# A change to a kernel

A Trainium2 kernel in Tile. Each change is traced through the code before it is run; then its result is given, and at the end why.

## The inputs

From the reference program:

~~~python
D_MODEL = 1024
BATCH = 1
SEQ = 512
DEPTH = 1
N_META = 16
BLOCK_Q = 128
DIFF_HEADS = 8
DIFF_HEAD_DIM = 64
DIFF_V_DIM = 2 * DIFF_HEAD_DIM
DIFF_QK = DIFF_HEADS * 2 * DIFF_HEAD_DIM
DIFF_WIDTH = DIFF_HEADS * DIFF_V_DIM
SB_HEADS = 16
SB_HEAD_DIM = 64
SB_WIDTH = SB_HEADS * SB_HEAD_DIM
IN_SIZES = [DIFF_QK, DIFF_QK, DIFF_WIDTH, DIFF_WIDTH,
            SB_WIDTH, SB_WIDTH, SB_WIDTH, SB_WIDTH,
            D_MODEL, D_MODEL]
IN_OFFSETS = [int(v) for v in np.cumsum(IN_SIZES)[:-1]]
N_IN = int(sum(IN_SIZES))
DN_ALPHA = (2.0 * DEPTH) ** 0.25
DN_BETA = (8.0 * DEPTH) ** -0.25
LN_EPS = 1e-5
RMS_EPS = 1e-5
kernel_name = 'hybrid_diffattn_stickbreaking_gated_merge'
_drawn_inputs = setup_inputs
def setup_inputs(seed: int = 0) -> dict:
    key = jax.random.key(seed)
    ks = jax.random.split(key, 14)
    f32 = jnp.float32
    x = jax.random.normal(ks[0], (BATCH, SEQ, D_MODEL), f32)
    meta_tokens = jax.random.normal(ks[1], (N_META, D_MODEL), f32)
    emb_ln_g = 1.0 + 0.02 * jax.random.normal(ks[2], (D_MODEL,), f32)
    emb_ln_b = 0.02 * jax.random.normal(ks[3], (D_MODEL,), f32)
    col_scale = np.concatenate([np.full((n,), DN_BETA if i in (2, 6) else 1.0, np.float32)
                                for i, n in enumerate(IN_SIZES)])
    w_in = jax.random.normal(ks[4], (DEPTH, D_MODEL, N_IN), f32) * (D_MODEL ** -0.5) * jnp.asarray(col_scale)
    b_gate = 0.01 * jax.random.normal(ks[5], (DEPTH, 2, D_MODEL), f32)
    diff_lambda = 0.1 * jax.random.normal(ks[6], (DEPTH, 4, DIFF_HEAD_DIM), f32)
    diff_subln_g = 1.0 + 0.02 * jax.random.normal(ks[7], (DEPTH, DIFF_V_DIM), f32)
    w_br_diff = jax.random.normal(ks[8], (DEPTH, DIFF_WIDTH, D_MODEL), f32) * (DIFF_WIDTH ** -0.5) * DN_BETA
    w_br_sb = jax.random.normal(ks[9], (DEPTH, SB_WIDTH, D_MODEL), f32) * (SB_WIDTH ** -0.5) * DN_BETA
    w_out = jax.random.normal(ks[10], (DEPTH, D_MODEL, D_MODEL), f32) * (D_MODEL ** -0.5) * DN_BETA
    ln_g = 1.0 + 0.02 * jax.random.normal(ks[11], (DEPTH, D_MODEL), f32)
    ln_b = 0.02 * jax.random.normal(ks[12], (DEPTH, D_MODEL), f32)
    return {'x': x, 'meta_tokens': meta_tokens, 'emb_ln_g': emb_ln_g, 'emb_ln_b': emb_ln_b,
            'w_in': w_in, 'b_gate': b_gate, 'diff_lambda': diff_lambda, 'diff_subln_g': diff_subln_g,
            'w_br_diff': w_br_diff, 'w_br_sb': w_br_sb, 'w_out': w_out, 'ln_g': ln_g, 'ln_b': ln_b}
def setup_inputs(seed=0):
    import zlib
    import numpy as np
    out = dict(_drawn_inputs(seed))
    spreads = {}
    factors = {'meta_tokens': 4.293,
     'emb_ln_g': 2.765,
     'emb_ln_b': 2.734,
     'b_gate': 34.679,
     'diff_lambda': 5.519,
     'diff_subln_g': 34.807,
     'ln_g': 7.984,
     'ln_b': 8.168}
    for name, (base, spread) in spreads.items():
        noise = np.random.default_rng([zlib.crc32(name.encode()), seed]).standard_normal(out[name].shape)
        drawn = base * np.exp(spread * noise) if base else spread * noise
        out[name] = __import__('jax').numpy.asarray(drawn.astype(out[name].dtype))
    for name, factor in factors.items():
        out[name] = (out[name] * factor).astype(out[name].dtype)
    return out
~~~

## The kernel

This version passes the check below. Parts that the changes do not touch are left out, as marked.

~~~python
from contextlib import ExitStack
import concourse.bass as bass
import concourse.tile as tile
from concourse import mybir
from concourse.bass import ds, ts
from concourse.masks import make_identity
from concourse._compat import with_exitstack
F32 = mybir.dt.float32
F32R = mybir.dt.float32r
BF16 = mybir.dt.bfloat16
AF = mybir.ActivationFunctionType
ALU = mybir.AluOpType
PSUM = bass.MemoryType.PSUM
P = 128
D = 1024
KT = D // P
S = 512
M = 16
L = M + S
NB = S // P
H2 = L // 2
EPS = 1e-5
LAM_INIT = 0.8 - 0.6
DN_ALPHA = 2.0 ** 0.25
NKEY = [M + P * (i + 1) for i in range(NB)]
AOFF = [0, 256, 640, 1152]
AW = 1792
ZOFF = [0, 144, 416, 816]
ZW = 1344
COL = dict(qd=0, kd=1024, vd=2048, gd=3072, qs=4096, ks=5120, vs=6144, gs=7168, md=8192, ms=9216)
ORDERED = [mybir.EngineType.PE, mybir.EngineType.DVE, mybir.EngineType.Activation, mybir.EngineType.Pool]
WARM = 14
TD = (0.85, 11.0, 14.5)
QOFF = [0, 96, 224, 352, 480]
LO, HI = slice(0, 64), slice(64, 128)
@with_exitstack
def hybrid_block_kernel(ctx: ExitStack, tc: tile.TileContext, x, meta, emb_g, emb_b, w_in, b_gate,
                        diff_lambda, subln_g, w_br_d, w_br_s, w_out, ln_g, ln_b, out):
    nc = tc.nc
    v, s, g, pe = nc.vector, nc.scalar, nc.gpsimd, nc.tensor
# ... lines 41 to 44 left out
    const = ctx.enter_context(tc.tile_pool(name="const", bufs=1))
    hpool = ctx.enter_context(tc.tile_pool(name="hT", bufs=1))
    wpool = ctx.enter_context(tc.tile_pool(name="w", bufs=3))
    ypool = ctx.enter_context(tc.tile_pool(name="y", bufs=1))
    gpool = ctx.enter_context(tc.tile_pool(name="g", bufs=6))
    early = ExitStack()
    apool = early.enter_context(tc.tile_pool(name="a", bufs=3))
    pj = ctx.enter_context(tc.tile_pool(name="pj", bufs=3, space=PSUM))
    psc = ctx.enter_context(tc.tile_pool(name="psc", bufs=2, space=PSUM))
    ptp = ctx.enter_context(tc.tile_pool(name="ptp", bufs=2, space=PSUM))
    pav = ctx.enter_context(tc.tile_pool(name="pav", bufs=1, space=PSUM))
    UNITS = [("d", h) for h in range(8)] + [("s", p) for p in range(8)]
    seq = [("qd", 0), ("qd", 1), ("kd", 0), ("vd", 0)]
    for u, (kind, n) in enumerate(UNITS):
        if u + 1 < len(UNITS):
            seq += [(x + UNITS[u + 1][0], UNITS[u + 1][1]) for x in "kv"]
            if u + 2 < len(UNITS):
                seq.append(("q" + UNITS[u + 2][0], UNITS[u + 2][1]))
            if kind == "s":
                seq += [("gd", n), ("gs", n)]
    seq += [("gd", 7), ("md", 0), ("md", 1), ("md", 2), ("gs", 7)]
    seq += [("md", j) for j in range(3, 8)] + [("BD", p) for p in range(4)] + [("ms", j) for j in range(4)]
    seq += [x for p in range(4) for x in ([("BS", p), ("ms", 4 + p)] if p < 2 else [("ms", 6), ("ms", 7), ("BS", 2)]
                                          if p == 2 else [("BS", 3)])]
    items, names, loads = [], [], []
    for n, (kind, i) in enumerate(seq):
        if kind in ("BD", "BS"):
            w = w_br_d if kind == "BD" else w_br_s
            (a11, a12), (a21, a22) = [[w[:, ts(k, 4), ts(2 * i + m, P)] for k in range(2)] for m in range(2)]
            o = len(loads)
            loads += [(a11, None), (a21, a11), (a21, a22), (a12, None), (a22, None)]
            items += [o, o + 1, (o + 2, o), o + 3, o + 2, o + 4, (None, o + 3)]
        elif n < 4:
            items += [None, None]
        else:
            c = COL[kind] + i * P
            items += [len(loads), len(loads) + 1]
            loads += [(w_in[:, ts(k, 4), c:c + P], None) for k in range(2)]
        names += [(kind, i)] * (len(items) - len(names))
    for c in range(2):
        loads += [(w_out[:, k, ts(c, 512)], None) for k in range(KT)]
    WOUT = len(loads) - 2 * KT
    left = [0] * len(loads)
    for item in items:
        for l in item if isinstance(item, tuple) else [item]:
            if l is not None:
                left[l] += 1
    for l in range(WOUT, len(loads)):
        left[l] = 1
    raw0 = ypool.tile([P, 4, KT, P], F32, tag="ys", name="raw0")
    raws, split, adds = {}, [], []
    rings = {False: ("raw", 6, []), True: ("rawa", 4, [])}
    state = {"l": 0, "h": 0, "sum": None, "n": 0}
    pools = {False: wpool}
    def first_load(n):
        kind, i = seq[n]
        nc.sync.dma_start(raw0[:, n], w_in[:, :, ds(COL[kind] + i * P, P)])
    def fetch(most=99):
        while state["l"] < len(loads) and most:
            l = state["l"]
            src, more = loads[l]
            tag, bufs, log = rings[more is not None]
            if len(log) >= bufs and left[log[-bufs]] or (more is not None) not in pools:
                return
            raw = pools[more is not None].tile([P, 4, P], F32, tag=tag, name=tag, bufs=bufs)
            nc.sync.dma_start(raw if l < WOUT else raw.rearrange("p a b -> p (a b)"), src)
            if more is not None:
                adds.append((state["n"], l, more))
            raws[l] = raw
            log.append(l)
            state["l"] += 1
            most -= 1
    def add_up(now):
        while adds and (now is None or adds[0][0] <= now):
            _, l, more = adds.pop(0)
            g.dma_start(raws[l], more, accum_op=ALU.add)
    def hi(h):
        assert len(split) == h
        item = items[h]
        for l in item if isinstance(item, tuple) else [item]:
            assert l not in [l for _, l, _ in adds], "not added up yet"
        if item is None:
            raw = raw0[:, h // 2, ts(h % 2, 4)]
        elif isinstance(item, tuple):
            first, second = item
            one = state["sum"] if first is None else raws[first]
            raw = one if first is None else pools[True].tile([P, 4, P], F32, tag="sum", name="sum", bufs=2)
            v.tensor_tensor(raw, one, raws[second], op=ALU.add)
            for l in item:
                if l is not None:
                    left[l] -= 1
            state["sum"] = raw
        else:
            raw = raws[item]
        wh, wl = [wpool.tile([P, 4, P], F32R, tag=w, name=w, bufs=6) for w in ("wh", "wl")]
        split.append((raw, wh, wl))
        s.copy(wh, raw)
    def lo(h, eng=v):
        raw, wh, wl = split[h]
        eng.tensor_tensor(wl, raw, wh.bitcast(F32), op=ALU.subtract)
        if isinstance(items[h], int):
            left[items[h]] -= 1
    AHEAD = 4
    def prep(h):
        state["n"] += 1
        add_up(state["n"] - 1)
        if h < len(items):
            hi(h)
            lo(h)
        fetch()
    def take(kind, i, count=2):
        h = state["h"]
        assert names[h:h + count] == [(kind, i)] * count, (names[h:h + count], kind, i)
        state["h"] += count
        return h
    def follow(ins, other):
        tc.add_manual_dep(ins, other.name, mybir.DependencyInfo(mybir.DependencyClass.NoSync, mybir.DependencyReason.DATA),
                          reason="order")
    def keep_order(first, engines=ORDERED):
        before = {}
        for ins in nc.cur_bb.bb.instructions[first:]:
            if ins.engine in engines:
                if ins.engine in before:
                    follow(ins, before[ins.engine])
                before[ins.engine] = ins
    start = ExitStack()
    sp = start.enter_context(tc.tile_pool(name="start", bufs=1))
    rp = start.enter_context(tc.tile_pool(name="startr", bufs=2))
    rows = sp.tile([16, P], F32, name="rows")
# ... lines 174 to 176 left out
    xts = [sp.tile([P, D], F32, name=f"xt{i}") for i in range(NB)]
    xns = [sp.tile([P, D], F32, name=f"xn{i}") for i in range(NB)]
    mt = sp.tile([P, D], F32, name="mt")[:M]
    small = sp.tile([P, 512], F32, name="small")
    rows2, lamb = small[:17, :P], small[:, P:P + 256].rearrange("p (a d) -> p a d", a=4)
    for o in (ts(0, 512), ts(1, 512)):
        nc.sync.dma_start(xts[0][:, o], x[0, ts(0, P), o])
    nc.sync.dma_start(xts[1], x[0, ts(1, P), :])
    nc.sync.dma_start(mt, meta)
    first_load(0)
    nc.sync.dma_start(xts[2], x[0, ts(2, P), :])
    first_load(1)
    nc.sync.dma_start(xts[3], x[0, ts(3, P), :])
    first_load(2)
    nc.sync.dma_start(rows2[0:16], b_gate[0].rearrange("a (k p) -> (a k) p", p=P))
    nc.sync.dma_start(rows2[16:17], subln_g)
    first_load(3)
    nc.sync.dma_start(lamb, diff_lambda[0].rearrange("a d -> (a d)").partition_broadcast(P))
    fetch(4)
    idents = const.tile([P, 192], F32, name="idents")
# ... lines 197 to 199 left out
    negone = const.tile([P, 1], F32, name="negone")
    g.memset(negone, -1.0)
    neghalf = const.tile([P, 1], F32, name="neghalf")
    g.memset(neghalf, -0.5)
    epsr = const.tile([P, 1], F32, name="epsr")
    g.memset(epsr, EPS)
    ones = sp.tile([P, P], F32, name="ones")
    g.memset(ones, 1.0 / P)
    onesm = const.tile([P, P], F32R, name="onesm")
    v.tensor_copy(onesm, ones)
    cols = const.tile([P, 33], F32, name="cols")
    g08 = const.tile([P, 1], F32, name="g08")
    nlam = const.tile([P, 1], F32, name="nlam")
    xmv = const.tile([P, NB, 2], F32, name="xmv")
    xrs = const.tile([P, NB], F32, name="xrs")
    hTh = hpool.tile([P, KT, 48 + L], F32R, tag="hTh", name="hTh")[:, :, 48:]
    hTl = hpool.tile([P, KT, 48 + L], F32R, tag="hTl", name="hTl")[:, :, 48:]
    neg = const.tile([P, M + P], F32, name="neg")
    g.memset(neg, 0.0)
    g.affine_select(neg, neg, pattern=[[-1, M + P]], compare_op=ALU.is_gt, fill=-1e30, base=M, channel_multiplier=1)
    def rstd_of(pool, var, rs, n):
        e = pool.tile([P, 1], F32, tag="lne", name="lne")
        g.tensor_tensor(e[:n], var, epsr[:n], op=ALU.add)
        g.tensor_tensor(rs, e[:n], neghalf[:n], op=ALU.pow)
    first = len(nc.cur_bb.bb.instructions)
    warm = pj.tile([P, 512], F32, tag="pj", name="warm")[:, :P]
    def fill(count):
        for n in range(count):
            pe.matmul(warm, ident, ident, start=True, stop=True)
    fill(WARM)
    av0 = pav.tile([P, 512], F32, tag="av", name="cp")
    pe.transpose(av0[:, :16], rows, ident[:16, :16])
    mmv = sp.tile([M, 2], F32, name="mmv")
    mrs = sp.tile([M, 1], F32, name="mrs")
    mn = sp.tile([M, D], F32, name="mn")
    stt, nmr = {}, {}
    def stats(i, c):
        if c == 0:
            stt[i] = rp.tile([P, 2, 6], F32, tag="lnst", name="lnst", bufs=5)
        xt, n = (xts[i], P) if i < NB else (mt, M)
        v.bn_stats(stt[i][:n, c, :], xt[:, ts(c, 512)])
    def rstd(i, shift=False):
        mv, rs, n = (xmv[:, i, :], xrs[:, i:i + 1], P) if i < NB else (mmv, mrs, M)
        v.bn_aggr(mv, stt[i][:n])
        rstd_of(rp, mv[:, 1:2], rs, n)
        if shift:
            nmr[i] = rp.tile([P, 1], F32, tag="nmr", name="nmr")
            g.tensor_tensor(nmr[i], mv[:, 0:1], negone, op=ALU.mult)
            g.tensor_tensor(nmr[i], nmr[i], rs, op=ALU.mult)
    def norm_s(i, o):
        s.activation(xns[i][:, o], xts[i][:, o], AF.Identity, scale=xrs[:, i:i + 1], bias=nmr[i])
    def norm_v(i, o):
        v.tensor_scalar(xns[i][:, o], xts[i][:, o], xmv[:, i, 0:1], xrs[:, i:i + 1], op0=ALU.subtract, op1=ALU.mult)
    def turn(i, tps, ks=range(KT)):
        for k in ks:
            pe.transpose(tps[k // 2][:, ts(2 * (k % 2) + i % 2, P)], xns[i][:, ts(k, P)], ident)
    A0 = [[apool.tile([P, S], F32R, tag=f"A{c}", name=f"A{c}") for c in range(2)] for n in range(2)]
    HEADS = ((0, LO, HI), (1, HI, LO))
    def q_hi(n):
        for c, own, _ in HEADS:
            s.activation(A0[n][c][own], pss[n][own], AF.Copy, scale=0.125)
    def q_lo(n):
        for c, own, oth in HEADS:
            a = A0[n][c]
            v.scalar_tensor_tensor(a[oth], pss[n][own], 0.125, a[own].bitcast(F32), op0=ALU.mult, op1=ALU.subtract)
    def banks(*of):
        return [pool.tile([P, 512], F32, tag=tag, name="bank") for pool, tag in of]
    PJ, SC, TP, AV = (pj, "pj"), (psc, "sc"), (ptp, "tp"), (pav, "av")
# ... lines 268 to 270 left out
    hF = ypool.tile([P, KT, L], F32, tag="yd", name="hF")
# ... lines 272 to 274 left out
    def scaled(b, k, eng=s):
        o, i = hF[:, k, ds(M + P * b, P)], tps[b // 2][k // 2][:, ts(2 * (k % 2) + b % 2, P)]
        if eng is s:
            s.activation(o, i, AF.Identity, scale=cols[:, k:k + 1], bias=cols[:, 8 + k:9 + k])
        else:
            v.tensor_scalar(o, i, cols[:, k:k + 1], cols[:, 8 + k:9 + k], op0=ALU.mult, op1=ALU.add)
    def query(n, o, w, k):
        pe.matmul(pss[n][:, ds(o, w)], raw0[:, n, k, :], hF[:, k, ds(M + o, w)], start=(k == 0), stop=(k == KT - 1))
    HALF = slice(M, M + 256), slice(M + 256, L)
    def high(half, k, copy):
        copy(hTh[:, k, HALF[half]], hF[:, k, HALF[half]])
    def low(half, k):
        o = HALF[half]
        v.tensor_tensor(hTl[:, k, o], hF[:, k, o], hTh[:, k, o].bitcast(F32), op=ALU.subtract)
    def norms(i):
        norm_v(i, X0)
        norm_v(i, X1)
    def stat(i):
        stats(i, 0)
        stats(i, 1)
        rstd(i, shift=(i == 0))
    def norm0():
        norm_v(0, X0)
        norm_s(0, X1)
        s.copy(cols[:, :16], av0[:, :16])
    def mnorm():
        v.tensor_scalar(mn, mt, mmv[:, 0:1], mrs, op0=ALU.subtract, op1=ALU.mult)
    def mturn():
        nonlocal tm
        tm, = banks(TP)
        for j in range(KT):
            pe.transpose(tm[:, ts(j, M)], mn[:, ts(j, P)], ident[:M, :M])
        pe.transpose(tm[:, 128:145], rows2, ident[:17, :17])
    def meta():
        o = hF[:, :, :M]
        tmv = tm[:, :KT * M].rearrange("p (k m) -> p k m", k=KT)
        v.tensor_tensor(o, tmv, cols[:, 0:8].unsqueeze(2).to_broadcast([P, KT, M]), op=ALU.mult)
        v.tensor_tensor(o, o, cols[:, 8:16].unsqueeze(2).to_broadcast([P, KT, M]), op=ALU.add)
    def low_meta():
        v.tensor_tensor(hTl[:, :, :M], hF[:, :, :M], hTh[:, :, :M].bitcast(F32), op=ALU.subtract)
    def more_banks():
        tps[1] += banks(SC, SC, TP)
    lsum = sp.tile([P, 2], F32, name="lsum")
    lscr = sp.tile([P, 64], F32, name="lscr")
    lexp = sp.tile([P, 2], F32, name="lexp")
    def lam0():
        for c in range(2):
            v.tensor_tensor_reduce(lscr, lamb[:, 2 * c, :], lamb[:, 2 * c + 1, :], 1.0, 0.0, ALU.mult, ALU.add,
                                   lsum[:, c:c + 1])
    def lam1():
        s.activation(lexp, lsum, AF.Exp)
    def lam2():
        v.tensor_scalar(nlam, lexp[:, 1:2], lexp[:, 0:1], -LAM_INIT, op0=ALU.subtract, op1=ALU.add)
    steps = dict(a=scaled, d=lambda b, k: scaled(b, k, v), x=lambda b, k: query(0, P * b, P, k),
                 y=lambda h, k: query(1, 256 * h, 256, k), s=lambda h, k: high(h, k, s.copy),
                 h=lambda h, k: high(h, k, v.tensor_copy), l=low, N=norms, S=stat)
# ... lines 331 to 335 left out
    def order(text):
        for step in text.split():
            if step in words:
                words[step]()
            else:
                steps[step[0]](*map(int, step[1:]))
# ... lines 342 to 351 left out
    def then():
        q_hi(1)
        q_lo(1)
# ... lines 355 to 357 left out
    def proj_tok(res, kind, i):
        n = take(kind, i)
        ps = pj.tile([P, 512], F32, tag="pj", name="ps")
# ... lines 361 to 370 left out
    def proj_pos(res, kind, i):
        n = take(kind, i)
        for c in range(2):
            ps = pj.tile([P, 512], F32, tag="pj", name="ps")
# ... lines 375 to 386 left out
    def gate(n, j, y):
        res = []
        yield from proj_tok(res, "g" + n, j)
        sg = gpool.tile([P, S], F32, tag="sg", name="sg")
        s.activation(sg, res[0], AF.Sigmoid)
        v.tensor_tensor(sg, res[0], sg, op=ALU.mult)
        g.tensor_tensor(y[:, j, :], sg, y[:, j, :], op=ALU.mult)
        yield 0.64
    sm = {}
    def merge_gate(c, j, t=None):
        res = []
        yield from proj_tok(res, "m" + "ds"[c], j)
        if t is None:
            t = gpool.tile([P, S], F32, tag="sg", name=f"sm{c}")
        s.activation(t, res[0], AF.Sigmoid, bias=cols[:, 16 + 8 * c + j:17 + 8 * c + j])
        sm[c, j] = t
        yield 0.64
    def run(proj, steps=()):
        steps, now = sorted(steps, key=lambda x: x[0]), 0.0
        for part in proj:
            for dt in part:
                now += dt
                while steps and steps[0][0] <= now:
                    steps.pop(0)[1]()
        for _, step in steps:
            step()
    with tc.tile_pool(name="att", bufs=1) as ap:
        apads = []
        for n in range(2):
            a = ap.tile([P, AW], F32, name=f"apad{n}")
# ... lines 417 to 420 left out
        for n in ("d", 0, 1):
            tails[n] = (ap.tile([P, P], F32R, name=f"v4{n}"), ap.tile([P, 32], F32R, name=f"a4{n}"))
            for t in tails[n]:
                g.memset(t.bitcast(F32), 0.0)
        keys = [[ap.tile([P, 2, L], F32R, name=f"k{c}{n}") for c in range(2)] for n in range(2)]
# ... lines 426 to 428 left out
        def stage_q(unit, kind, n):
            res = []
            yield from proj_tok(res, "q" + kind, n)
            ps = res[0]
            A = [apool.tile([P, S], F32R, tag=f"A{c}", name=f"A{c}") for c in range(2)]
            for c, own, oth in ((0, LO, HI), (1, HI, LO)):
                s.activation(A[c][own], ps[own], AF.Copy, scale=0.125)
                v.scalar_tensor_tensor(A[c][oth], ps[own], 0.125, A[c][own].bitcast(F32), op0=ALU.mult,
                                       op1=ALU.subtract)
            unit["A"] = A
            yield 0.64
        def stage_k(unit, kind, n):
            pss = []
            proj = proj_pos(pss, "k" + kind, n)
            K = keys[n % 2]
# ... lines 444 to 453 left out
        def stage_v(unit, kind, n):
            pss = []
            proj = proj_pos(pss, "v" + kind, n)
            vT = ap.tile([P, L], F32, tag="vT", name="vT")
            for m in range(2):
                while len(pss) == m:
                    yield next(proj, 0.33)
                s.copy(vT[:, ts(m, H2)], pss[m][:, :H2])
            unit["vT"] = vT
        def values(unit, kind):
            vT = unit["vT"]
            tv = ptp.tile([P, 512], F32, tag="tp", name="tv")
# ... lines 466 to 468 left out
            V = [ap.tile([P, 4, P], F32R, tag=f"v{c}", name=f"V{c}") for c in range(2)]
            t4 = ptp.tile([P, 512], F32, tag="tp", name="t4")[:M, :P]
            pe.transpose(t4, vT[:, 512:528], ident)
            if kind == "d":
                s.copy(V[0][:, :3, :], tvv[:, :3, :])
                v.tensor_tensor(V[1][:, :3, :], tvv[:, :3, :], V[0][:, :3, :].bitcast(F32), op=ALU.subtract)
                vf = ap.tile([P, P], F32, tag="vf", name="vf")
# ... lines 476 to 491 left out
        def logits(A, K, i):
            nk, q = NKEY[i], A[:, ts(i, P)]
            if 2 * nk <= 512:
                ps = psc.tile([P, 512], F32, tag="sc", name="sc")
                pe.matmul(ps[:, :2 * nk].rearrange("p (a n) -> p a n", a=2), q, K[:, :, :nk], start=True, stop=True)
                yield ps, 0, nk, ps[:, nk:2 * nk]
                return
            for k0, n in [(0, nk)] if nk <= 512 else [(0, H2), (H2, H2)]:
                ps = psc.tile([P, 512], F32, tag="sc", name="sc")
                for m in range(2):
                    pe.matmul(ps[:, :n], q, K[:, m, k0:k0 + n], start=(m == 0), stop=(m == 1))
                yield ps, k0, n, None
        def with_lo(lo, b, t):
            if lo is None:
                return b
            v.tensor_tensor(t, lo, b, op=ALU.add)
            return t
        def transposed(ta, a, head):
            def full(t, o, i, j):
                pe.transpose(t[:, o:o + P], a[:, AOFF[i] + j * P:AOFF[i] + (j + 1) * P], ident)
            def strip(t, o, i, rot=True):
                c = AOFF[i] + (i + 1) * P
                pe.transpose(t[:, ds(o if rot else o - 96, P)], a[:, c:c + P], turned if rot else ident)
            def split(t, w, n, o=0):
                h = ap.tile([P, w], F32R, tag=f"ah{n}", name=f"ah{n}")
                l = ap.tile([P, w], F32R, tag=f"al{n}", name=f"al{n}")
                s.copy(h, t[:, o:o + w])
                v.tensor_tensor(l, t[:, o:o + w], h.bitcast(F32), op=ALU.subtract)
                return h, l
            def part0():
                t0 = ptp.tile([P, 512], F32, tag="tp", name="t0")
                for i in range(4):
                    full(t0, i * P, i, 0)
                ta[0] = split(t0, 512, 0)
            def part1():
                t1 = ptp.tile([P, 512], F32, tag="tp", name="t1")
                strip(t1, 0, 0)
                strip(t1, 416, 3, rot=False)
                for i in range(1, 4):
                    full(t1, 32 + (i - 1) * P, i, 1)
                ta[1] = split(t1, 416, 1)
                a4, t4 = tails[head][1], t1[:M, 416:448]
                s.copy(a4[:M], t4)
                if head == "d":
                    s.copy(a4[64:64 + M], t4)
                v.tensor_tensor(a4[32:32 + M], t4, a4[:M].bitcast(F32), op=ALU.subtract)
            def part2():
                t2 = ptp.tile([P, 512], F32, tag="tp", name="t2")
# ... lines 540 to 545 left out
                if head == "d":
                    ta[3] = ap.tile([P, 160], F32, tag="ah3", name="af3")
# ... lines 548 to 552 left out
        def d_scores(unit, h):
            K = unit["K"]
            A = unit["A"]
            bias = ap.tile([P, L], F32, tag="bias", name="bias", bufs=2)
# ... lines 557 to 563 left out
            E = [ap.tile([P, ZW], F32, tag=f"e{c}", name=f"e{c}", bufs=2) for c in range(2)]
            mn = ap.tile([P, NB, 2, 2], F32, tag="mn", name="mn", bufs=2)
            zs = ap.tile([P, NB, 2], F32, tag="zs", name="zs", bufs=2)
            rz = ap.tile([P, NB, 2], F32, tag="rz", name="rz", bufs=2)
# ... lines 568 to 590 left out
        def d_values(unit, ta):
            (vh, vl), vf = unit["V"]
            v4, a4 = tails["d"]
            av = pav.tile([P, 512], F32, tag="av", name="av")
# ... lines 595 to 605 left out
            sq = ap.tile([P, S], F32, tag="sq", name="sq")
            s.activation(sq, av, AF.Square)
            sqh = gpool.tile([P, S], F32R, tag="sg", name="sqh")
            sql = gpool.tile([P, S], F32R, tag="sg", name="sql")
# ... lines 610 to 612 left out
        def d_norm(unit, h):
            av, sq = unit["av"], unit["sq"]
            ms = ptp.tile([P, 512], F32, tag="tp", name="ms")
            pe.matmul(ms, onesm, sq[0], start=True, stop=False)
            pe.matmul(ms, onesm, sq[1], start=False, stop=True)
            r = ap.tile([P, S], F32, tag="sq", name="r")
            s.activation(r, ms, AF.Ln, bias=epsr)
            s.activation(r, r, AF.Exp, scale=-0.5)
            state["exp"] = nc.cur_bb.bb.instructions[-1]
            v.scalar_tensor_tensor(ydT[:, h, :], av, g08, r, op0=ALU.mult, op1=ALU.mult)
        def s_scores(unit, c):
            K = unit["K"]
            A = unit["A"]
            a = apads[c]
            sg = ap.tile([P, ZW], F32, tag="e0", name="sgm", bufs=2)
            om = ap.tile([P, ZW], F32, tag="e1", name="om", bufs=2)
            for i in reversed(range(NB)):
                nk, z0 = NKEY[i], ZOFF[i]
                for n, (ps, k0, use, lo) in enumerate(logits(A[c], K[c], i)):
# ... lines 632 to 639 left out
                    follow(nc.cur_bb.bb.instructions[-1], state["exp"])
                    s.activation(sg[:, o], ps[:, :use], AF.Sigmoid)
                rev = om[:, z0:z0 + nk][:, ::-1]
                v.tensor_tensor_scan(rev, rev, rev, 1.0, ALU.mult, ALU.min)
                v.tensor_tensor(a[:, ds(AOFF[i], nk - 1)], sg[:, ds(z0, nk - 1)], om[:, ds(z0 + 1, nk - 1)],
                                op=ALU.mult)
                yield
        def s_values(unit, c, p, ta):
            V = unit["V"]
            v4, a4 = tails[c]
            own, oth = ((LO, HI), (HI, LO))[c]
            av = pav.tile([P, 512], F32, tag="av", name="av")
            pe.matmul(av, V[c][:, 0, :], ta[0][0], start=True, stop=False)
            pe.matmul(av[:, QOFF[4]:], v4, a4, start=False, stop=False)
            for j in range(1, 4):
                o = av[:, QOFF[j]:]
                pe.matmul(o, V[c][:, j, :], ta[j][0], start=False, stop=False)
                pe.matmul(o, V[c][:, j, :], ta[j][1], start=False, stop=False)
            pe.matmul(av, V[c][:, 0, :], ta[0][1], start=False, stop=True)
            half = ap.tile([P, S], F32, tag="sq", name="half")
            s.copy(half[own], av[oth])
            v.tensor_tensor(ysT[own, p, :], av[own], half[own], op=ALU.add)
        def keys_values(unit, kind, n):
            return [stage_k(unit, kind, n), stage_v(unit, kind, n)]
        def spread(gen, t0, dt, count):
            return [(t0 + dt * m, lambda: next(gen)) for m in range(count)]
        units = [{} for _ in UNITS]
        for n in range(2):
            units[n]["A"] = A0[n]
        run([stage_k(units[0], *UNITS[0])], [(2.7, then)])
        for half in range(2):
            prep(8 + half)
        run([stage_v(units[0], *UNITS[0])])
        ydT = ypool.tile([P, 8, S], F32, tag="yd", name="ydT")
        ysT = ypool.tile([P, 8, S], F32, tag="ys", name="ysT")
        keep_order(first)
        pending = []
        for u, (kind, n) in enumerate(UNITS):
            unit = units[u]
            last = u + 1 == len(UNITS)
            proj = [] if last else keys_values(units[u + 1], *UNITS[u + 1])
            if u + 2 < len(UNITS):
                proj.append(stage_q(units[u + 2], *UNITS[u + 2]))
            steps = pending + [(0.6, lambda unit=unit: values(unit, kind))]
            pending = []
            if kind == "d":
                ta = {}
                steps += spread(d_scores(unit, n), 0.0, TD[0], 10)
                parts = transposed(ta, apads[n % 2], "d")
                steps += [(TD[1] + 0.7 * m, f) for m, f in enumerate(parts)]
                steps.append((TD[2], lambda: d_values(unit, ta)))
                pending = [(3.0 if n < 7 else 1.0, lambda unit=unit, n=n: d_norm(unit, n))]
            else:
                if n == 0:
                    for a in apads:
                        for i in range(NB):
                            g.memset(a[:, ds(AOFF[i] + NKEY[i] - 1, 1)], 0.0)
                if last:
                    proj += [gate("d", n, ydT), merge_gate(0, 0), merge_gate(0, 1), merge_gate(0, 2), gate("s", n, ysT)]
                else:
                    proj += [gate("d", n, ydT), gate("s", n, ysT)]
                for c in range(2):
                    ta = {}
                    steps += spread(s_scores(unit, c), 4.4 * c + (2.0 if n == 0 and c == 0 else 0.0), 0.85, 5)
                    parts = transposed(ta, apads[c], c)
                    steps += [(7.0 + 6.5 * c + 0.7 * m, f) for m, f in enumerate(parts)]
                    steps.append((10.5 + 6.5 * c, lambda c=c, ta=ta: s_values(unit, c, n, ta)))
            run(proj, steps)
    early.close()
    first = len(nc.cur_bb.bb.instructions)
    lp = ctx.enter_context(tc.tile_pool(name="late", bufs=1))
    lr = ctx.enter_context(tc.tile_pool(name="later", bufs=2))
    pools[True] = lp
    LEFT, RIGHT = ts(0, 256), ts(1, 256)
    def operands(y):
        gh, gl = [lp.tile([P, 7, 4, 256], F32R, tag=n, name=n) for n in ("gh", "gl")]
        def part(i):
            a, b = y[:, i, :], y[:, i + 4, :]
            t = [lp.tile([P, 256], F32, tag="tmp", name="t", bufs=8) for n in range(4)]
            v.tensor_tensor(t[0], a[:, LEFT], a[:, RIGHT], op=ALU.subtract)
            v.tensor_tensor(t[2], a[:, RIGHT], b[:, RIGHT], op=ALU.subtract)
            v.tensor_tensor(t[1], t[2], a[:, LEFT], op=ALU.subtract)
            v.tensor_tensor(t[3], t[1], b[:, LEFT], op=ALU.add)
            for n, src in enumerate((a[:, LEFT], b[:, LEFT], b[:, RIGHT], *t)):
                s.copy(gh[:, n, i, :], src)
                v.tensor_tensor(gl[:, n, i, :], src, gh[:, n, i, :].bitcast(F32), op=ALU.subtract)
        return (gh, gl), [lambda i=i: part(i) for i in range(4)]
    def pair(kind, p, G, t, done):
        h = take(kind, p, 7)
        gh, gl = G
        of = [(pj, "pj")] * 3 if p % 2 == 0 else [(psc, "sc"), (psc, "sc"), (ptp, "tp")]
        x, z, y = [pool.tile([P, 512], F32, tag=tag, name="q")[:, :256] for pool, tag in of]
        u, z7, w, c11, c22, c21 = [lp.tile([P, 256], F32, tag="tmp", name="t", bufs=8) for n in range(6)]
        def product(q, bank, n, start=True):
            prep(h + q + AHEAD)
            _, wh, wl = split[h + q]
            for k in range(4):
                for m, (a, b) in enumerate(((wh, gh), (wh, gl), (wl, gh))):
                    pe.matmul(bank, a[:, k, :], b[:, n, k, :], start=start and k == 0 and m == 0, stop=k == 3 and m == 2,
                              skip_group_check=not start)
                yield 0.35
        yield from product(0, x, 0)
        s.copy(u, x)
        yield from product(1, z, 5)
        s.copy(z7, z)
        yield from product(2, x, 4, False)
        s.copy(w, x)
        yield from product(3, y, 1)
        v.tensor_tensor(c11, y, u, op=ALU.add)
        yield from product(4, x, 3, False)
        v.tensor_tensor(c22, z7, x, op=ALU.subtract)
        v.tensor_tensor(t[0][:, LEFT], t[0][:, LEFT], c11, op=ALU.mult)
        v.tensor_tensor(t[1][:, RIGHT], t[1][:, RIGHT], c22, op=ALU.mult)
        yield from product(5, z, 6, False)
        v.tensor_tensor(c21, z, w, op=ALU.subtract)
        v.tensor_tensor(t[1][:, LEFT], t[1][:, LEFT], c21, op=ALU.mult)
        done(1)
        yield from product(6, x, 2, False)
        v.tensor_tensor(t[0][:, RIGHT], x, t[0][:, RIGHT], op=ALU.mult)
        done(0)
    MD = [sm[0, j] if j < 3 else lp.tile([P, S], F32, tag="td", name="td", bufs=5) for j in range(8)]
    G, parts = operands(ydT)
    run([merge_gate(0, j, MD[j]) for j in range(3, 8)], [(0.3 + 5.4 * i, f) for i, f in enumerate(parts)])
    for p in range(4):
        run([pair("BD", p, G, MD[2 * p:2 * p + 2], lambda m: None)])
    SS = ypool.tile([P, KT, S], F32, tag="yd", name="ss")
    G, parts = operands(ysT)
    run([merge_gate(1, j, SS[:, j, :]) for j in range(4)], [(0.3 + 4.8 * i, f) for i, f in enumerate(parts)])
    MH = [None] * KT
    ML = ypool.tile([P, KT, S], F32R, tag="ys", name="ml")
    def merged(j):
        t = SS[:, j, :]
        v.tensor_tensor(t, t, MD[j], op=ALU.add)
        pool, tag, bufs = (gpool, "sg", 6) if j < 3 else (lp, "td", 5)
        MH[j] = pool.tile([P, S], F32R, tag=tag, name="mh", bufs=bufs)
        s.copy(MH[j], t)
        v.tensor_tensor(ML[:, j, :], t, MH[j].bitcast(F32), op=ALU.subtract)
    def split_out(c, k):
        l = WOUT + c * KT + k
        raw = raws[l].rearrange("p a b -> p (a b)")
        s.copy(WO[c][0][:, k, :], raw)
        v.tensor_tensor(WO[c][1][:, k, :], raw, WO[c][0][:, k, :].bitcast(F32), op=ALU.subtract)
        left[l] -= 1
        fetch()
    for p in range(4):
        steps = []
        if p == 2:
            run([merge_gate(1, j, SS[:, j, :]) for j in (6, 7)])
        if p == 3:
            WO = [[hpool.tile([P, KT, 512], F32R, tag=f"hT{x}", name=f"wo0{x}") for x in "hl"]]
            steps = [(1.5 + 1.2 * k, lambda k=k: split_out(0, k)) for k in range(6)]
        run([pair("BS", p, G, [SS[:, 2 * p + m, :] for m in range(2)], lambda m, p=p: merged(2 * p + m))], steps)
        if p < 2:
            run([merge_gate(1, 4 + p, SS[:, 4 + p, :])])
    def half(tag, name):
        return wpool.tile([P, 4, P], F32, tag=tag, name=name, bufs=6).rearrange("p a b -> p (a b)")
    vec, hrs = {}, [[None, None] for t in range(NB)]
    def load_half(c):
        tag = ("wh", "wl")[c]
        for name, src in (("eg", emb_g), ("eb", emb_b)):
            vec[name, c] = half({"eg": "wh", "eb": "wl"}[name], name)
            nc.sync.dma_start(vec[name, c], src[ts(c, 512)].partition_broadcast(P))
        for t in range(NB):
            hrs[t][c] = half(tag, "hr")
            nc.sync.dma_start(hrs[t][c], x[0, ts(t, P), ts(c, 512)])
    def residual(t, c):
        hr = hrs[t][c]
        v.scalar_tensor_tensor(hr, hr, xmv[:, t, 0:1], vec["eg", c], op0=ALU.subtract, op1=ALU.mult)
        v.scalar_tensor_tensor(hr, hr, xrs[:, t:t + 1], vec["eb", c], op0=ALU.mult, op1=ALU.add)
    load_half(0)
    for k in range(6, KT):
        split_out(0, k)
    load_half(1)
    residual(0, 0)
    WO.append([lp.tile([P, KT, 512], F32R, tag=f"g{x}", name=f"wo1{x}") for x in "hl"])
    lgb = ypool.tile([P, 2, D], F32, tag="yd", name="lgb")
    nc.scalar.dma_start(lgb[:, 0, :], ln_g[0].partition_broadcast(P))
    nc.scalar.dma_start(lgb[:, 1, :], ln_b[0].partition_broadcast(P))
    sts = [lr.tile([P, 4, 6], F32, tag="fst", name="fst", bufs=4) for t in range(NB)]
    for c in range(2):
        for t in range(NB):
            st, final = sts[t], t == NB - 1
            for o, w in [(0, 256), (256, 256)] if final and c else [(0, 512)]:
                r, hr = ds(o, w), hrs[t][c]
                ps = pj.tile([P, 512], F32, tag="pj", name="pso")[:, :w]
                for n, k in enumerate((0, 1, 2, 3, 4, 5, 7, 6)):
                    mh, ml = MH[k][:, ts(t, P)], ML[:, k, ts(t, P)]
                    wh, wl = WO[c][0][:, k, r], WO[c][1][:, k, r]
                    pe.matmul(ps, mh, wh, start=(n == 0), stop=False)
                    pe.matmul(ps, mh, wl, start=False, stop=False)
                    pe.matmul(ps, ml, wh, start=False, stop=(n == KT - 1))
                v.scalar_tensor_tensor(hr[:, r], hr[:, r], DN_ALPHA, ps, op0=ALU.mult, op1=ALU.add)
                w = 256 if final else 512
                for n in range(o // w, 2 if final and not c else o // w + 1):
                    v.bn_stats(st[:, (512 // w) * c + n, :], hr[:, ts(n, w)])
            if c == 0:
                split_out(1, 2 * t)
                split_out(1, 2 * t + 1)
                if t + 1 < NB:
                    residual(t + 1, 0)
                residual(t, 1)
                continue
            mv = lr.tile([P, 2], F32, tag="fmv", name="fmv")
            rs = lr.tile([P, 1], F32, tag="frs", name="frs")
            v.bn_aggr(mv, st[:, :4 if final else 2])
            rstd_of(lr, mv[:, 1:2], rs, P)
            def shift(c, o, w):
                a = hrs[t][c][:, ds(o, w)]
                v.scalar_tensor_tensor(a, a, mv[:, 0:1], lgb[:, 0, ds(512 * c + o, w)], op0=ALU.subtract, op1=ALU.mult)
            def scale(c, o, w):
                a = hrs[t][c][:, ds(o, w)]
                v.scalar_tensor_tensor(a, a, rs, lgb[:, 1, ds(512 * c + o, w)], op0=ALU.mult, op1=ALU.add)
            shift(0, 0, 512)
            if final:
                a = hrs[t][1][:, 256:]
                shift(1, 256, 256)
                s.mul(a, a, rs)
                g.tensor_tensor(a, a, lgb[:, 1, 768:], op=ALU.add)
            scale(0, 0, 512)
            shift(1, 0, 256 if final else 512)
            scale(1, 0, 256 if final else 512)
            for h in range(2):
                nc.sync.dma_start(out[0, ts(t, P), ts(h, 512)], hrs[t][h])
    keep_order(first, ORDERED + [mybir.EngineType.SP])
_INS = ['x', 'meta_tokens', 'emb_ln_g', 'emb_ln_b', 'w_in', 'b_gate', 'diff_lambda', 'diff_subln_g', 'w_br_diff',
        'w_br_sb', 'w_out', 'ln_g', 'ln_b']
_OUTS = [((1, 512, 1024), 'float32')]
def kernel(**inputs):
# ... lines 868 to 874 left out
    for name in _INS:
        a = _np.ascontiguousarray(inputs[name])
        arrays[f"in_{name}_dram"] = a
        args.append(nc.dram_tensor(f"in_{name}_dram", a.shape, _mybir.dt.from_np(a.dtype), kind="ExternalInput").ap())
    for i, (shape, dtype) in enumerate(_OUTS):
        dt = _mybir.dt.from_np(_np.dtype(dtype))
        args.append(nc.dram_tensor(f"out_{i}_dram", shape, dt, kind="ExternalOutput").ap())
    with _tile.TileContext(nc, schedule_with_timeline_sim=True) as tc:
        hybrid_block_kernel(tc, *args)
    r = _run(nc, [arrays], core_ids=[0])
    got = tuple(r.results[0][f"out_{i}_dram"] for i in range(len(_OUTS)))
    return got[0]
~~~

## The check

Each version is built for the chip and then run in the instruction-level simulator with its race detector on. The run must end, and the outputs must be finite and agree with the reference within bounds. A version can fail by a data race, a semaphore race, a deadlock, NaN or inf, wrong values, a read of memory that it has not written, or a refusal by the build. The simulator fills memory that was never written with NaN and refuses most reads of bytes that still belong to an earlier tile. Tile gives a tile its slot at its first write; tiles of one tag take their slots in the order in which the code first writes them, while other ready work may be reordered; a deadlock over slots is found when the kernel is built.

## Change 1, to the kernel above

~~~diff
--- before.py
+++ after.py
@@ -63,9 +63,8 @@
             if kind == "s":
                 seq += [("gd", n), ("gs", n)]
     seq += [("gd", 7), ("md", 0), ("md", 1), ("md", 2), ("gs", 7)]
-    seq += [("md", j) for j in range(3, 8)] + [("BD", p) for p in range(4)] + [("ms", j) for j in range(4)]
-    seq += [x for p in range(4) for x in ([("BS", p), ("ms", 4 + p)] if p < 2 else [("ms", 6), ("ms", 7), ("BS", 2)]
-                                          if p == 2 else [("BS", 3)])]
+    seq += [("md", j) for j in range(3, 8)] + [("ms", 0), ("ms", 1)] + [("BD", p) for p in range(4)]
+    seq += [("ms", j) for j in range(2, 7)] + [("BS", p) for p in range(3)] + [("ms", 7), ("BS", 3)]
     items, names, loads = [], [], []
     for n, (kind, i) in enumerate(seq):
         if kind in ("BD", "BS"):
@@ -92,9 +91,9 @@
     for l in range(WOUT, len(loads)):
         left[l] = 1
     raw0 = ypool.tile([P, 4, KT, P], F32, tag="ys", name="raw0")
-    raws, split, adds = {}, [], []
+    raws, split, sums, later = {}, [], {}, []
     rings = {False: ("raw", 6, []), True: ("rawa", 4, [])}
-    state = {"l": 0, "h": 0, "sum": None, "n": 0}
+    state = {"l": 0, "h": 0, "n": 0}
     pools = {False: wpool}
     def first_load(n):
         kind, i = seq[n]
@@ -109,33 +108,24 @@
             raw = pools[more is not None].tile([P, 4, P], F32, tag=tag, name=tag, bufs=bufs)
             nc.sync.dma_start(raw if l < WOUT else raw.rearrange("p a b -> p (a b)"), src)
             if more is not None:
-                adds.append((state["n"], l, more))
+                g.dma_start(raw, more, accum_op=ALU.add)
             raws[l] = raw
             log.append(l)
             state["l"] += 1
             most -= 1
-    def add_up(now):
-        while adds and (now is None or adds[0][0] <= now):
-            _, l, more = adds.pop(0)
-            g.dma_start(raws[l], more, accum_op=ALU.add)
+    def add(h):
+        first, second = items[h]
+        one = sums.pop(True) if first is None else raws[first]
+        raw = one if first is None else pools[True].tile([P, 4, P], F32, tag="sum", name="sum", bufs=2)
+        v.tensor_tensor(raw, one, raws[second], op=ALU.add)
+        for l in items[h]:
+            if l is not None:
+                left[l] -= 1
+        sums[h] = sums[True] = raw
     def hi(h):
         assert len(split) == h
         item = items[h]
-        for l in item if isinstance(item, tuple) else [item]:
-            assert l not in [l for _, l, _ in adds], "not added up yet"
-        if item is None:
-            raw = raw0[:, h // 2, ts(h % 2, 4)]
-        elif isinstance(item, tuple):
-            first, second = item
-            one = state["sum"] if first is None else raws[first]
-            raw = one if first is None else pools[True].tile([P, 4, P], F32, tag="sum", name="sum", bufs=2)
-            v.tensor_tensor(raw, one, raws[second], op=ALU.add)
-            for l in item:
-                if l is not None:
-                    left[l] -= 1
-            state["sum"] = raw
-        else:
-            raw = raws[item]
+        raw = raw0[:, h // 2, ts(h % 2, 4)] if item is None else sums.pop(h) if isinstance(item, tuple) else raws[item]
         wh, wl = [wpool.tile([P, 4, P], F32R, tag=w, name=w, bufs=6) for w in ("wh", "wl")]
         split.append((raw, wh, wl))
         s.copy(wh, raw)
@@ -147,11 +137,14 @@
     AHEAD = 4
     def prep(h):
         state["n"] += 1
-        add_up(state["n"] - 1)
         if h < len(items):
             hi(h)
             lo(h)
+        if h + 1 < len(items) and isinstance(items[h + 1], tuple):
+            add(h + 1)
         fetch()
+        while later and later[0][0] <= state["n"]:
+            later.pop(0)[1]()
     def take(kind, i, count=2):
         h = state["h"]
         assert names[h:h + count] == [(kind, i)] * count, (names[h:h + count], kind, i)
@@ -715,21 +708,23 @@
         gh, gl = [lp.tile([P, 7, 4, 256], F32R, tag=n, name=n) for n in ("gh", "gl")]
         def part(i):
             a, b = y[:, i, :], y[:, i + 4, :]
-            t = [lp.tile([P, 256], F32, tag="tmp", name="t", bufs=8) for n in range(4)]
-            v.tensor_tensor(t[0], a[:, LEFT], a[:, RIGHT], op=ALU.subtract)
-            v.tensor_tensor(t[2], a[:, RIGHT], b[:, RIGHT], op=ALU.subtract)
-            v.tensor_tensor(t[1], t[2], a[:, LEFT], op=ALU.subtract)
-            v.tensor_tensor(t[3], t[1], b[:, LEFT], op=ALU.add)
-            for n, src in enumerate((a[:, LEFT], b[:, LEFT], b[:, RIGHT], *t)):
-                s.copy(gh[:, n, i, :], src)
-                v.tensor_tensor(gl[:, n, i, :], src, gh[:, n, i, :].bitcast(F32), op=ALU.subtract)
+            t = lp.tile([P, 4, 256], F32, tag="tmp", name="t", bufs=2)
+            v.tensor_tensor(t[:, 0, :], a[:, LEFT], a[:, RIGHT], op=ALU.subtract)
+            v.tensor_tensor(t[:, 2, :], a[:, RIGHT], b[:, RIGHT], op=ALU.subtract)
+            v.tensor_tensor(t[:, 1, :], t[:, 2, :], a[:, LEFT], op=ALU.subtract)
+            v.tensor_tensor(t[:, 3, :], t[:, 1, :], b[:, LEFT], op=ALU.add)
+            for o, src in ((slice(0, 1), a[:, LEFT].unsqueeze(1)), (slice(1, 3), b.rearrange("p (a n) -> p a n", a=2)),
+                           (slice(3, 7), t)):
+                s.copy(gh[:, o, i, :], src)
+                v.tensor_tensor(gl[:, o, i, :], src, gh[:, o, i, :].bitcast(F32), op=ALU.subtract)
         return (gh, gl), [lambda i=i: part(i) for i in range(4)]
     def pair(kind, p, G, t, done):
         h = take(kind, p, 7)
         gh, gl = G
         of = [(pj, "pj")] * 3 if p % 2 == 0 else [(psc, "sc"), (psc, "sc"), (ptp, "tp")]
         x, z, y = [pool.tile([P, 512], F32, tag=tag, name="q")[:, :256] for pool, tag in of]
-        u, z7, w, c11, c22, c21 = [lp.tile([P, 256], F32, tag="tmp", name="t", bufs=8) for n in range(6)]
+        tmp = lp.tile([P, 4, 256], F32, tag="tmp", name="t", bufs=2)
+        u, z7, w = c11, c22, c21 = [tmp[:, n, :] for n in range(3)]
         def product(q, bank, n, start=True):
             prep(h + q + AHEAD)
             _, wh, wl = split[h + q]
@@ -759,21 +754,32 @@
         done(0)
     MD = [sm[0, j] if j < 3 else lp.tile([P, S], F32, tag="td", name="td", bufs=5) for j in range(8)]
     G, parts = operands(ydT)
-    run([merge_gate(0, j, MD[j]) for j in range(3, 8)], [(0.3 + 5.4 * i, f) for i, f in enumerate(parts)])
+    early_ms = [gpool.tile([P, S], F32, tag="sg", name="sm1") for j in range(2)]
+    run([merge_gate(0, j, MD[j]) for j in range(3, 8)] + [merge_gate(1, j, early_ms[j]) for j in range(2)],
+        [(0.3 + 7.5 * i, f) for i, f in enumerate(parts)])
     for p in range(4):
         run([pair("BD", p, G, MD[2 * p:2 * p + 2], lambda m: None)])
-    SS = ypool.tile([P, KT, S], F32, tag="yd", name="ss")
+    ss = ypool.tile([P, KT, S], F32, tag="yd", name="ss")
+    MS = early_ms + [ss[:, j, :] for j in range(2, 8)]
     G, parts = operands(ysT)
-    run([merge_gate(1, j, SS[:, j, :]) for j in range(4)], [(0.3 + 4.8 * i, f) for i, f in enumerate(parts)])
+    run([merge_gate(1, j, MS[j]) for j in range(2, 7)], [(0.3 + 5.5 * i, f) for i, f in enumerate(parts)])
     MH = [None] * KT
     ML = ypool.tile([P, KT, S], F32R, tag="ys", name="ml")
-    def merged(j):
-        t = SS[:, j, :]
-        v.tensor_tensor(t, t, MD[j], op=ALU.add)
+    def rounded(j):
         pool, tag, bufs = (gpool, "sg", 6) if j < 3 else (lp, "td", 5)
         MH[j] = pool.tile([P, S], F32R, tag=tag, name="mh", bufs=bufs)
-        s.copy(MH[j], t)
-        v.tensor_tensor(ML[:, j, :], t, MH[j].bitcast(F32), op=ALU.subtract)
+        s.copy(MH[j], MS[j])
+    def rest(j):
+        v.tensor_tensor(ML[:, j, :], MS[j], MH[j].bitcast(F32), op=ALU.subtract)
+    def merged(j):
+        wait = 6 if j < 6 else 1
+        if j < 6:
+            g.dma_start(MS[j], MD[j], accum_op=ALU.add)
+        else:
+            v.tensor_tensor(MS[j], MS[j], MD[j], op=ALU.add)
+        later.append((state["n"] + wait, lambda: rounded(j)))
+        later.append((state["n"] + wait + 1, lambda: rest(j)))
+        later.sort(key=lambda x: x[0])
     def split_out(c, k):
         l = WOUT + c * KT + k
         raw = raws[l].rearrange("p a b -> p (a b)")
@@ -783,14 +789,11 @@
         fetch()
     for p in range(4):
         steps = []
-        if p == 2:
-            run([merge_gate(1, j, SS[:, j, :]) for j in (6, 7)])
         if p == 3:
+            run([merge_gate(1, 7, MS[7])])
             WO = [[hpool.tile([P, KT, 512], F32R, tag=f"hT{x}", name=f"wo0{x}") for x in "hl"]]
-            steps = [(1.5 + 1.2 * k, lambda k=k: split_out(0, k)) for k in range(6)]
-        run([pair("BS", p, G, [SS[:, 2 * p + m, :] for m in range(2)], lambda m, p=p: merged(2 * p + m))], steps)
-        if p < 2:
-            run([merge_gate(1, 4 + p, SS[:, 4 + p, :])])
+            steps = [(0.8 + 1.6 * k, lambda k=k: split_out(0, k)) for k in range(5)]
+        run([pair("BS", p, G, MS[2 * p:2 * p + 2], lambda m, p=p: merged(2 * p + m))], steps)
     def half(tag, name):
         return wpool.tile([P, 4, P], F32, tag=tag, name=name, bufs=6).rearrange("p a b -> p (a b)")
     vec, hrs = {}, [[None, None] for t in range(NB)]
@@ -806,16 +809,21 @@
         hr = hrs[t][c]
         v.scalar_tensor_tensor(hr, hr, xmv[:, t, 0:1], vec["eg", c], op0=ALU.subtract, op1=ALU.mult)
         v.scalar_tensor_tensor(hr, hr, xrs[:, t:t + 1], vec["eb", c], op0=ALU.mult, op1=ALU.add)
+    rounded(6)
+    rest(6)
+    later.clear()
     load_half(0)
-    for k in range(6, KT):
+    for k in range(5, KT):
         split_out(0, k)
     load_half(1)
-    residual(0, 0)
     WO.append([lp.tile([P, KT, 512], F32R, tag=f"g{x}", name=f"wo1{x}") for x in "hl"])
     lgb = ypool.tile([P, 2, D], F32, tag="yd", name="lgb")
-    nc.scalar.dma_start(lgb[:, 0, :], ln_g[0].partition_broadcast(P))
-    nc.scalar.dma_start(lgb[:, 1, :], ln_b[0].partition_broadcast(P))
     sts = [lr.tile([P, 4, 6], F32, tag="fst", name="fst", bufs=4) for t in range(NB)]
+    MEANWHILE = [[lambda: residual(0, 0)] + [lambda k=k: split_out(1, k) for k in range(3)],
+                 [lambda: residual(1, 0)] + [lambda k=k: split_out(1, k) for k in range(3, 6)],
+                 [lambda: residual(2, 0)] + [lambda k=k: split_out(1, k) for k in range(6, 8)] + [lambda: residual(0, 1)],
+                 [lambda: residual(3, 0)] + [lambda t=t: residual(t, 1) for t in range(1, 3)],
+                 [lambda: residual(3, 1)], [], [], []]
     for c in range(2):
         for t in range(NB):
             st, final = sts[t], t == NB - 1
@@ -828,16 +836,17 @@
                     pe.matmul(ps, mh, wh, start=(n == 0), stop=False)
                     pe.matmul(ps, mh, wl, start=False, stop=False)
                     pe.matmul(ps, ml, wh, start=False, stop=(n == KT - 1))
+                if o == 0:
+                    for work in MEANWHILE[NB * c + t]:
+                        work()
+                    if t == 0 and c == 0:
+                        nc.scalar.dma_start(lgb[:, 0, :], ln_g[0].partition_broadcast(P))
+                        nc.scalar.dma_start(lgb[:, 1, :], ln_b[0].partition_broadcast(P))
                 v.scalar_tensor_tensor(hr[:, r], hr[:, r], DN_ALPHA, ps, op0=ALU.mult, op1=ALU.add)
                 w = 256 if final else 512
                 for n in range(o // w, 2 if final and not c else o // w + 1):
                     v.bn_stats(st[:, (512 // w) * c + n, :], hr[:, ts(n, w)])
             if c == 0:
-                split_out(1, 2 * t)
-                split_out(1, 2 * t + 1)
-                if t + 1 < NB:
-                    residual(t + 1, 0)
-                residual(t, 1)
                 continue
             mv = lr.tile([P, 2], F32, tag="fmv", name="fmv")
             rs = lr.tile([P, 1], F32, tag="frs", name="frs")
~~~

### Trace

1. The hunks, in order.
 - Sequence: `("ms", 0), ("ms", 1)` move before BD, then `ms` 2..6, BS 0..2, `ms` 7, BS 3.
 - State: `sums` and `later` replace `adds` and `state["sum"]`.
 - `fetch`: the accumulating Pool DMA follows its load at once.
 - `add(h)` is split out of `hi`. `prep(h)` calls `add(h + 1)`, then `fetch`, then runs `later`.
 - `operands` and `pair`: tag `tmp` becomes two slots of [P, 4, 256], with c11, c22 and c21 aliased to u, z7 and w.
 - `early_ms`: two `sg` tiles. `MS` mixes them with `ss` (tag `yd`).
 - `merged` becomes an addition plus `rounded` and `rest`, both deferred through `later`; these write `MH` and `ML`.
 - BS loop: `ms` 7 runs before BS 3, with five `split_out` steps.
 - After the loop: `rounded(6)`, `rest(6)`, `later.clear()`, `split_out` 5..7.
 - Output loop: `MEANWHILE` holds the residuals and the second `split_out` set, and the `lgb` DMAs move.

2. Does the new sequence match the takes? The runs take md 3..7, ms 0, 1, BD 0..3, ms 2..6, BS 0..2, ms 7, BS 3. That is the order of `seq`, so the assert in `take` holds.

3. Are the loads present when `add` reads them? For a pair starting at item h0, the items are o, o+1, (o+2, o), o+3, o+2, o+4, (None, o+3). `prep(h0+1)` calls `add(h0+2)`, and `prep(h0+5)` calls `add(h0+6)`. The `rawa` ring has four slots and each pair uses two of them. Load o+2 of pair p+2 needs o+2 of pair p, freed at `lo(h0+4)` of pair p, well before its own use. The `raw` ring takes three per pair. Where no `ms` loads lie between, load o+3 of pair p+2 waits for `prep(h0+5)` of pair p, again in time. For BD 0, `pools[True]` is set fourteen items before h0, or about ten preps before its first prep. The loads are there.

4. Can the in-place sum spoil an earlier reader? `add(h0+6)` overwrites the tile of item h0+2 during `prep(h0+5)`. Both `s.copy(wh, raw)` and the `lo` subtraction of h0+2 were issued in `prep(h0+2)`, and Tile adds the write-after-read wait. The key `True` equals 1, but item 1 is never a tuple. Clean.

5. The accumulating DMA reads and writes `raw` after the Sync DMA. A shared tile gives Tile a dependency, hence a completion wait. Two DMAs are unordered by queue alone, as the Trainium skill's DMA page says, and this semaphore is what orders them. The same applies to `g.dma_start(MS[j], MD[j], accum_op=ALU.add)`: MS[j] was last written by the VectorE multiply in `pair`, a tracked access. Both sides are F32 SBUF, and the issuer is GpSimd, which the accumulate requires.

6. Do the aliases in `pair` hold? c11 = y + u overwrites u, whose only use is that instruction. c22 = z7 - x overwrites z7, and c21 = z - w overwrites w, each at its last use. In `operands`, planes 1:3 get b's halves, plane 0 gets a's left half and planes 3:7 get t[0..3], matching the old n order. The bytes of `tmp` are 2 × 4 KiB against 8 × 1 KiB before, so equal.

7. Slots of `sg` (six): MD0..2 and `early_ms` hold five. MH1 takes the sixth; MH0 comes after the MD1 and MD0 additions. `td` (five): MH3, MH5 and MH4 come after both reads of each pair. At MH7, MD6 is still live but MD7 has just been read, so one slot is free, as in the old order of MH7 before `merged(6)`. No deadlock shows here.

8. Does every deferred call run? For BS 0, `merged(1)` queues `rounded(1)` at n+6 and `rest(1)` at n+7, where n counts preps. BS 1 supplies seven preps, so these run. `merged(0)`, one prep later, has keys up to n+8, also inside BS 1 (last prep n+8). For BS 2, `merged(5)` and `merged(4)` need up to n+8; after `merged(5)` come one prep of BS 2, two of `ms` 7 if each half preps once, and seven of BS 3. These are met too, even counting only BS 3's.

9. The last pair, BS 3, with N the prep count after product 5. `done(1)` comes between product 5 and product 6 and calls `merged(7)`. There `wait = 6 if j < 6 else 1` gives 1, so `rounded(7)` has key N+1 and `rest(7)` has key `state["n"] + wait + 1` = N+2. Product 6 starts with `prep(h + q + AHEAD)`, making n = N+1. The loop `while later and later[0][0] <= state["n"]` runs `rounded(7)` and stops, since N+2 > N+1. Product 6 has no further prep. `done(0)` calls `merged(6)`, queuing `rounded(6)` at N+2 and `rest(6)` at N+3.

10. Does anything prep after that? The extra steps of this run are `split_out` calls, which call `fetch` but not `prep`; so does everything after it. The code then runs `rounded(6)`, `rest(6)` and `later.clear()`. The clear discards the pending `rest(7)` unexecuted.

11. Who else writes `ML[:, 7, :]`? Only `rest(j)` writes ML: `v.tensor_tensor(ML[:, j, :], MS[j], MH[j].bitcast(F32), ...)`. With j = 7 dropped, plane 7 of `ML` has no writer. The output loop has k = 7 in `(0, 1, 2, 3, 4, 5, 7, 6)` and forms `ml = ML[:, k, ts(t, P)]`, which `pe.matmul(ps, ml, wh, ...)` loads. `ML` shares tag `ys`, bufs=1, with `ysT` and `raw0`; its first writes take that slot. Plane 7 therefore still holds `ysT` bytes, and the simulator refuses such a read.

12. Remaining places. `WO` first set: W4 and W5 become fetchable at `prep(h0+5)`, which is product 1 of BS 3, while `split_out(0, 4)` is at 7.2; in time. W8..W10 follow the release of W2..W4. `residual(t, c)` precedes each use: (0,1) is in entry 2, (3,1) in entry 4. `lgb` is read only in c = 1. Planes 0 and 1 of `ss` are unused because `MS[0:2]` are `early_ms`. The omitted bodies of `proj_tok` and the others do not touch ML as far as the printed names go.

13. Weighing: steps 2 to 8 and 12 show no earlier fault. Step 9 is arithmetic on program text, certain on every schedule. The first output tile's matmul at k = 7 should read a plane of `ML` never written under that tile. The refused read is expected before any wrong value can be compared.

Verdict before the run: it reads memory that it has not written, or goes out of bounds (chance of passing: 3 in 100).

### Result

The version read memory that it had not written, or went out of bounds.

~~~text
RuntimeError: Attempt to read data for sbuf tensor ml_7950 (id: 1066) accessed memory that's potentially conflicting with
  - ysT_610 (line 667, id: 94)
~~~

## Trying a fix

Steps 9 to 11 found it: `ml_7950` is `ML`, whose plane 7 never gets `rest(7)`, so the read meets `ysT_610`, the previous `ys` tile. A repair must run every call still queued after BS 3; draining `later` in place of `later.clear()` does that.

~~~diff
--- before.py
+++ after.py
@@ -810,7 +810,6 @@
         v.scalar_tensor_tensor(hr, hr, xmv[:, t, 0:1], vec["eg", c], op0=ALU.subtract, op1=ALU.mult)
         v.scalar_tensor_tensor(hr, hr, xrs[:, t:t + 1], vec["eb", c], op0=ALU.mult, op1=ALU.add)
-    rounded(6)
-    rest(6)
-    later.clear()
+    while later:
+        later.pop(0)[1]()
     load_half(0)
     for k in range(5, KT):
~~~

The queue then holds `rest(7)`, `rounded(6)` and `rest(6)` in key order, so each runs once and all eight planes of `ML` are written before the output matmuls. No tile is added; `MH[7]` is already rounded. `lgb` follows `ss` in tag `yd` and now also waits for `rest(7)`, which precedes it. A race or wrong value later in the rewritten output loop could still have been hidden, but the printed accounting shows none. Chance of passing: 88 in 100.

The patched version passed the check.

The run confirms that the patch cures the fault: the queue, drained in order, gives plane 7 of `ML` its write, and no second fault shows in the simulator; the patched version was not run on a chip. Each drained call is work that the output loop needs, so no order is added for its own sake, and the change keeps its deferral. Skipping the clear alone would not do, since no later `prep` runs the queue.

## Why change 1 failed

The deciding rule, that most reads of bytes that still belong to an earlier tile are refused, comes from the check's description; the lost write comes from the code. Before the change these lines were protected because `merged` wrote `ML[:, j, :]` at once, with no queue in between.

A chip would be harmed (not run): by the code, plane 7 would hold stale `ysT` bytes in place of the rounding remainder, giving wrong sums.

The trace in hindsight. The trace's verdict was right, and by the true cause. Steps 9 and 10 decided it and hold; step 11 named the victim.

One clause of step 10 is loose: not everything after the run calls `fetch`, since `load_half` and `residual` do not. Neither calls `prep`, so the step's point stands.

The last sentence of step 12 rested on left-out bodies, that of `proj_tok` among them, and so did the ten preps of step 3. Step 8's two preps for `ms` 7 are also unprinted, though BS 3 alone suffices. The patched version keeps the other hunks, so its pass settles the slot, accumulate and alias doubts of steps 3 to 7 for the simulator only, taken together.

To carry over. When a change defers writes to a queue keyed on a counter, count the last trip: list the calls that the final increment leaves pending and those queued after it, and match that list against whatever runs by hand afterwards.
